# A change to a kernel

A Trainium2 kernel in raw Bass. Each change is traced through the code before it is run; then its result is given, and at the end why.

## The inputs

From the reference program:

~~~python
D_MODEL = 1024
BATCH = 1
SEQ = 256
DEPTH = 2
GRID_W = 64
CTX_LEN = 256
N_MIXERS = 3
N_MOD = 9
D_FF = 2816
MACARON_W = 0.5
NORM_EPS = 1e-6
NEG_INF = -1e9
DA_HEADS = 8
DA_HEAD_DIM = 64
DA_Q_BLOCK = 128
ROPE_BASE = 10000.0
ROPE_PAIRS = DA_HEAD_DIM // 4
NA_HEADS = 16
NA_HEAD_DIM = D_MODEL // NA_HEADS
NA_ROWS = 8
NA_COLS = 16
RW_HEAD = 64
RW_HEADS = D_MODEL // RW_HEAD
RW_DECAY_LORA = 64
RW_AAA_LORA = 64
RW_GATE_LORA = 160
RW_LN_EPS = 64e-5
RMS_EPS = 1e-6
Q_BLOCK = 128
MLA_HEADS = 4
MLA_NOPE = 64
MLA_ROPE = 32
MLA_V = 64
MLA_Q_LORA = 256
MLA_KV_LORA = 128
MLA_WIDTH = MLA_HEADS * MLA_V
ROPE_THETA = 10000.0
GDN_HEADS = 4
GDN_DK = 128
GDN_DV = 128
GDN_CONV = 4
GDN_CHUNK = 64
GDN_WIDTH = GDN_HEADS * GDN_DV
MOBA_HEADS = 4
MOBA_DH = 64
MOBA_BLOCK = 256
MOBA_TOPK = 3
MOBA_WIDTH = MOBA_HEADS * MOBA_DH
T5_BUCKETS = 32
T5_MAX_DIST = 2048
MIX_WIDTH = MLA_WIDTH + GDN_WIDTH + MOBA_WIDTH
IN_COLS = sum(IN_SIZES)
_drawn_inputs = setup_inputs
def setup_inputs(seed=0):
    out = dict(first_inputs(seed))
    for name, value in second_inputs(seed + 1).items():
        if name != "x":
            out[name + "_2"] = value
    return out
def setup_inputs(seed=0):
    import zlib
    import numpy as np
    out = dict(_drawn_inputs(seed))
    spreads = {}
    factors = {'da_subln_g': 3.15,
     'na_rpb': 5.884,
     'norm_w_2': 6.126,
     'mla_q_norm_2': 8.0,
     'mla_kv_norm_2': 8.0,
     'gdn_norm_w_2': 8.0,
     't5_table_2': 3.663,
     'final_norm_w_2': 2.808}
    for name, (base, spread) in spreads.items():
        noise = np.random.default_rng([zlib.crc32(name.encode()), seed]).standard_normal(out[name].shape)
        drawn = base * np.exp(spread * noise) if base else spread * noise
        out[name] = __import__('jax').numpy.asarray(drawn.astype(out[name].dtype))
    for name, factor in factors.items():
        out[name] = (out[name] * factor).astype(out[name].dtype)
    return out
~~~

## The kernel

This version passes the check below. Parts that the changes do not touch are left out, as marked.

~~~python
from contextlib import ExitStack, contextmanager
import numpy as np
import concourse.bass as bass
from concourse import mybir
F32 = mybir.dt.float32
F32R = mybir.dt.float32r
ALU = mybir.AluOpType
ACT = mybir.ActivationFunctionType
AX = mybir.AxisListType
P = 128
D = 1024
DC = D // P
CTX, SEQ = 256, 256
T = CTX + SEQ
TT = T // P
LAYERS = 2
N_MOD = 9
# ... lines 18 to 23 left out
ADA_HEAD = 5
# ... lines 25 to 44 left out
def _constants():
# ... lines 46 to 54 left out
    low = []
# ... lines 56 to 126 left out
        before = [t.n for t, _ in tallies]
# ... lines 128 to 139 left out
def build(nc, A, out, const, tab_dram, rows_dram):
    with ExitStack() as ctx:
        def sb(name, shape):
            return ctx.enter_context(nc.sbuf_tensor(name, shape, F32))
        def sem(name):
            return ctx.enter_context(nc.semaphore(name))
        banks = ctx.enter_context(nc.psum_tensor("banks", [P, 8, 512], F32))
        psum = [banks[:, b, :] for b in range(8)]
        hT = sb("hT", [P, DC, T])
        with nc.sbuf_tensor("scratch", [P, 2 * DC * T], F32) as scratch:
            pass
        uR = ctx.enter_context(nc.sbuf_tensor("uR", [P, 2, DC, T], F32R))
        with nc.sbuf_tensor("gR", [P, 2, F0, T], F32R) as gR:
            pass
        big = sb("big", [P, 24 * T])
        yT = sb("yT", [P, DC, T])
# ... lines 156 to 160 left out
        mod = sb("mod", [P, LAYERS, N_MOD * DC, 2])
        coefA = sb("coefA", [P, 6, DC, 2])
# ... lines 163 to 167 left out
        half = sb("half", [P, 2, T])
        rootR = ctx.enter_context(nc.sbuf_tensor("rootR", [P, 2, 2 * TT], F32R))
        identR = ctx.enter_context(nc.sbuf_tensor("identR", [P, P], F32R))
        with nc.sbuf_tensor("ada_buf", [P, 768 + DC * ADA_N], F32) as ada_buf:
# ... lines 172 to 306 left out
        vec_step = sem("vec_step")
# ... lines 308 to 318 left out
        n_ready = sem("n_ready")
# ... lines 320 to 505 left out
        FILLS = {"ffn00": 2, "da": 1, "ffn01": 2, "ffn10": 2, "na": 1}
        ADA_KS = (range(0, 5), range(5, DC))
# ... lines 508 to 525 left out
        def da_products():
            plan, uses, full, turn = {}, [0] * 8, 0, 0
            def take(key, bank=None, counted=1):
                nonlocal full, turn
                full += counted
                if bank is None:
# ... lines 532 to 537 left out
            for n in DA_STEPS:
                g, i = da_unit(n)
                if i is not None and n >= -4:
                    take(("unit", n))
                for what, after in (("stats", 3), ("spread", 4)):
                    h = da_head(n, after)
                    if h is not None:
# ... lines 545 to 572 left out
        def fill_parts(st, j):
            if st == "na":
# ... lines 575 to 583 left out
        for st in run:
# ... lines 585 to 587 left out
            elif st in ("da", "na"):
# ... lines 589 to 594 left out
        def _(sp):
# ... lines 596 to 645 left out
            for st in run:
# ... lines 647 to 663 left out
                elif st == "na":
# ... lines 665 to 722 left out
        def shape_of(st):
            return (CTX, [1]) if st in ("ffn11", "na") else (0, [0, 1])
        def triple(st, k):
            return ring3[:, 0 if k == 0 else 1 + k % 2] if st.startswith("ffn") else bigc[:, 3 * k:3 * k + 3, :]
        SUB = {"ffn00": (0, 0), "da": (0, 1), "ffn01": (0, 2), "ffn10": (1, 0), "na": (1, 1), "ffn11": (1, 2)}
# ... lines 728 to 730 left out
        def _(pe):
            gemm, small, opsum = Banks(0, 4), Banks(4, 2), Banks(6, 2)
            tl = {k: Tally() for k in ("u", "g", "w", "sq", "sum", "diag", "qkv", "v", "probn", "probT", "bias", "on",
                                       "vh", "aa", "ada", "adat", "p", "sq2", "half", "summed")}
            mm = nc.tensor.matmul
            def ada_mul(w, landed, value, o=psum[6], ks=range(DC)):
                if ks[0] == 0:
# ... lines 738 to 742 left out
                for k in ks:
# ... lines 744 to 746 left out
                if ks[-1] == DC - 1:
# ... lines 748 to 767 left out
            def fill_mul(st, j, o, ks=range(DC)):
                parts = fill_parts(st, j)
                if j == 0 and st in ADA_STAGES:
                    if ks[0] == 0:
                        ada_landed[0] += 16 * (FC // 2 + 1)
                        pe.wait_ge(ada_half[1], ada_landed[0])
                    ada_mul(chunks_of(parts), ada_half[0], ada_landed[0], o, ks)
                    return
                if ks[0] == 0:
                    fills[j].up(16 * len(parts))
                ada_mul(chunks_of(parts), fill_in[j], fills[j].now(), o, ks)
# ... lines 779 to 798 left out
            def spread(n, o=None, full=small_full):
                pe.wait_ge(diag_ready, tl["diag"].up())
                o = sbank() if o is None else o
# ... lines 802 to 805 left out
            def own_stats():
                o = sbank()
                for k in (4, 5, 6, 7, None):
                    if k is None:
# ... lines 810 to 812 left out
                    a = normsum if k is None else sqx[:, k, :]
                    for t in range(TT):
                        ins = mm(o[:, t * P:t * P + STAT_W], a[:, t * P:t * P + P], ones[:, 0:STAT_W],
                                 start=k == 4 and t == 0, stop=k is None and t == TT - 1)
# ... lines 817 to 820 left out
            def head_together(os, u0):
                w = weights(0, DC, 256)
                late = [x[:, 1, 0:DC * 256].rearrange("p (k n) -> p k n", k=DC) for x in (wh, wl)]
                def unit(k, j):
                    return product_step(os[j], both(late if j == 2 else w, k, slice(j % 2 * P, j % 2 * P + P)),
                                        both(u2, k, slice(0, T)), k == 0, k == DC - 1)
                for k in range(DC):
# ... lines 828 to 836 left out
                    if k == 3:
                        head_mul(3)
                        pe.wait_ge(w_half, tl["half"].up())
# ... lines 840 to 847 left out
            def last_sums():
                o, n = sbank(), tl["sq"].n
                tl["sq"].up(DC)
                for k in range(DC - 2, DC):
                    pe.wait_ge(sq_ready, n + k + 1)
                    for t in range(SEQ // P):
                        a = CTX + t * P
                        ins = mm(o[:, t * P:t * P + STAT_W], yT[:, k, a:a + P], ones[:, 0:STAT_W],
# ... lines 856 to 864 left out
            def postnorm(st, c0):
                total, last8 = triple(st, 0), triple(st, DC - 1)
                l, sub = SUB[st]
# ... lines 868 to 878 left out
                def gate(s):
                    return wide(coefG[:, 3 * l + sub, DC - 1, s:s + 1], STAT_W)
# ... lines 881 to 883 left out
                column_sums(0, total[:, 0], all_ones).then_inc(sums_full, 1)
                column_sums(1, total[:, 1], all_ones)
# ... lines 886 to 888 left out
                column_sums(3, total[:, 2], all_ones, True, False)
                pe.wait_ge(p_ready, tl["p"].up())
                column_sums(3, last8[:, 2], gate, False, True).then_inc(sums_full, 1)
                to, n = run[run.index(st) + 1], FILLS.get(st, 0)
# ... lines 893 to 895 left out
                o, turned = (psum[0], psum[1]) if to in ("da", "na") else (psum[6], psum[7])
# ... lines 897 to 907 left out
            def product3(o, parts):
                for n, (a, b, wait) in enumerate(parts):
                    if wait is not None:
# ... lines 911 to 917 left out
            def together(os, ws, rhs, waits, rhs2=None, joined=0):
                def unit(k, j):
                    return product_step(os[j], both(ws[j // 2], k, slice(j % 2 * P, j % 2 * P + P)),
# ... lines 921 to 935 left out
            def by_halves():
                pe.wait_ge(w_half, tl["half"].up())
                return [x[:, 0, :].rearrange("p (k n) -> p k n", k=DC) for x in (wh, wl)], (w_lo, tl["w"].up())
            def first_weights():
                w = weights(0, DC, 256)
                pe.wait_ge(w_half, tl["half"].up())
                return [w, [x[:, 1, 0:DC * 256].rearrange("p (k n) -> p k n", k=DC) for x in (wh, wl)]]
            def both(pair, *at):
                return [x[(slice(None), *at)] for x in pair]
            u2 = (uR[:, 0], uR[:, 1])
            g2 = (gR[:, 0], gR[:, 1])
            def out_proj(src, c0, kc, ready, r0, turned):
                def blocks(first, bs=range(4)):
                    for b in bs:
                        w = weights(b % 2, kc, P)
                        product3(gbank()[:, 0:T - c0],
                                 [(both(w, k, slice(0, P)), both(src, k, slice(c0, T)),
# ... lines 953 to 964 left out
            def da_heads():
# ... lines 966 to 980 left out
                for n in DA_STEPS:
                    g, i = da_unit(n)
                    if i is not None:
# ... lines 984 to 987 left out
                        if i < 4:
                            j = i % 2
                            if n >= -4:
                                product3(o, [(both(w, k, slice(j * P, j * P + P)), both(u2, k), None)
                                             for k in range(DC)]).then_inc(ga_full, 1)
                        else:
                            t = i - 4
                            product3(o[:, 0:256], [(both(u2, k, slice(t * P, t * P + P)), both(w, k), None)
# ... lines 996 to 1007 left out
                    if h is not None:
# ... lines 1009 to 1014 left out
                    if h is not None:
# ... lines 1016 to 1046 left out
                    if 0 <= k < DC:
                        pe.wait_ge(on_ready, tl["on"].up())
                        for j in range(2):
                            ins = product_step(os[j], both(w, k, slice(j * P, j * P + P)), both(u2, k), k == 0, k == DC - 1)
# ... lines 1051 to 1060 left out
            def na_heads():
# ... lines 1062 to 1072 left out
                for ins in together([*os[0:2], os[2][:, 0:SEQ], os[3][:, 0:SEQ]], ws, lambda k: both(u2, k),
                                    [u0 + 2 * (k + 1) for k in range(DC)], lambda k: both(u2, k, slice(CTX, T))):
# ... lines 1075 to 1077 left out
                for m in NA_STEPS:
# ... lines 1079 to 1084 left out
                    if i is not None and m >= -4:
# ... lines 1086 to 1090 left out
                        if i < 4:
                            a = CTX * (i // 2)
                            product3(o[:, 0:T - a], [(both(w, k, slice(i % 2 * P, i % 2 * P + P)), both(u2, k, slice(a, T)), None)
                                                     for k in range(DC)]).then_inc(ga_full, 1)
                        else:
                            t = i - 4
                            product3(o[:, 0:256], [(both(u2, k, slice(t * P, t * P + P)), both(w, k),
# ... lines 1098 to 1133 left out
                    if m in NA_KS:
                        k = NA_KS.index(m)
                        pe.wait_ge(on_ready, tl["on"].up())
                        for c_ in range(2):
                            ins = product_step(os[c_][:, 0:SEQ], both(w, k, slice(c_ * P, c_ * P + P)),
                                               both(u2, k, slice(CTX, T)), k == 0, k == DC - 1)
# ... lines 1140 to 1145 left out
            def hybrid(l):
# ... lines 1147 to 1170 left out
                for tok in HY_PE:
                    kind, *at_ = tok
                    if kind == "W":
# ... lines 1174 to 1176 left out
                        if b == 0:
                            late = HY_BLOCKS[1]
                            w[n] = weights(0, DC, 256)
                            if l == 0:
                                pe.wait_ge(w_half, tl["half"].up())
# ... lines 1182 to 1184 left out
                            def unit(k, c_):
                                return product_step(psum[c_][:, 0:SEQ], both(w[late if c_ == 2 else n], k, slice(c_ % 2 * P, c_ % 2 * P + P)),
                                                    both(u2, k, slice(CTX, T)), k == 0, k == DC - 1)
                            for k in range(DC):
# ... lines 1189 to 1191 left out
                                if l and k == DC // 2 - 2:
                                    pe.wait_ge(w_half, tl["half"].up())
# ... lines 1194 to 1209 left out
                        if n == 14:
                            ins = product3(o[:, j * width:j * width + width],
                                           [(both(u2, k, slice(CTX + j * P, CTX + j * P + P)), both(w[n], k), None)
                                            for k in range(DC)])
                        else:
                            a, e = (j * P, min(j * P + P, width))
                            ins = product3(o[0:e - a, j * SEQ:j * SEQ + SEQ],
                                           [(both(w[n], k, slice(a, e)), both(u2, k, slice(CTX, T)),
# ... lines 1218 to 1328 left out
                    elif kind == "Ms":
                        pe.wait_ge(we_done, last(l, HY_ACT, ("We", 0), ("We", 1)))
                        o = take(*tok)
                        for t in range(2):
                            for k in range(2):
                                mm(o[:, t:t + 1], half[:, 0, k * SEQ + t * P:k * SEQ + t * P + P], ones[:, 0:1],
                                   start=(k == 0), stop=(k == 1))
                        for t in range(2):
                            ins = mm(o[:, 2 + t:3 + t], half[:, 1, t * P:t * P + P], ones[:, 0:1], start=True, stop=True)
# ... lines 1338 to 1425 left out
                    elif kind == "O":
                        b, j = at_
                        cols = slice(j * P, j * P + P)
                        if b == 0:
# ... lines 1430 to 1433 left out
                            for k in (2 * j, 2 * j + 1):
                                for c_ in range(2):
                                    ins = product_step(w["two"][c_][:, 0:SEQ], both(w["out"], k, slice(c_ * P, c_ * P + P)),
                                                       both(u2, k, slice(CTX, T)), k == 0, k == DC - 1)
# ... lines 1438 to 1440 left out
                        if b == 1:
                            pe.wait_ge(*((w_lo, tl["w"].up()) if j else (w_half, tl["half"].up())))
# ... lines 1443 to 1452 left out
                        ins = product3(w["o"][:, a:a + SEQ],
                                       [(both(w["out"], k, cols), both(u2, k, slice(CTX, T)), None) for k in range(DC)])
# ... lines 1455 to 1481 left out
            for st in run:
                c0, streams = shape_of(st)
                if st.startswith("ffn"):
                    u0 = tl["u"].n
                    tl["u"].up(DC * len(streams))
                    def gates(first, carries, halves=False):
                        for s in range(2):
                            if s and first and st != run[0] and not carries:
                                ada_turn()
                            if first and s == 0:
# ... lines 1492 to 1494 left out
                                else:
                                    made = together(os, first_weights(), lambda k: both(u2, k, slice(c0, T)),
                                                    [u0 + len(streams) * (k + 1) for k in range(DC)],
# ... lines 1498 to 1508 left out
                            for a in range(1 if first else 0, 2):
# ... lines 1510 to 1512 left out
                                product3(o[:, 0:T - c0],
                                         [(both(w, k, slice(a * P, a * P + P)), both(u2, k, slice(c0, T)),
# ... lines 1515 to 1537 left out
                elif st in ("da", "na"):
# ... lines 1539 to 1542 left out
                    for b in range(1, 4):
                        w = weights(b % 2, DC, 256)
                        for j in range(2):
                            o = gbank()
                            product3(o[:, 0:T - c0], [(both(w, k, slice(j * P, j * P + P)), both(u2, k, slice(c0, T)), None)
# ... lines 1548 to 1569 left out
        def _(act):
# ... lines 1571 to 1574 left out
            def do(ins, *signals):
                ins.then_inc(act_step, 1)
                act.wait_ge(act_step, own.up())
                for s in signals:
                    act.sem_inc(s, 1)
            A_ = nc.scalar.activation
            def product(pool=None):
                pool = pool or gemm
                b, full, _ = pool.take()
                act.wait_ge(gemm_full if pool is gemm else small_full, full)
                return psum[b], (gemm_free if pool is gemm else small_free)[b - pool.first]
            def ada_load(n, i, h):
                l, c = divmod(n, N_MOD * D // ADA_N)
                ks = slice(ADA_KS[h][0], ADA_KS[h][-1] + 1)
                cols = slice(c * ADA_N, (c + 1) * ADA_N) if i is None else bass.ds(i * ADA_N + c * ADA_N, ADA_N)
                act.dma_start(adaw[ADA_HEAD - 1][:, ks, :], ada_cols[l][:, ks, cols]).then_inc(ada_half[h], 16)
# ... lines 1591 to 1595 left out
            def fill_bank(to):
                return psum[0] if to in ("da", "na") else psum[6]
# ... lines 1598 to 1604 left out
            def squares(ks):
                for k in ks:
                    act.wait_ge(h_ready, tl["h"].up())
                    A_(sqx[:, k, :], hT[:, k, :], ACT.Square).then_inc(sq_ready, 1)
            def scaled(l, sub, k, streams, src=None, *free):
                for s in streams:
                    a = slice(s * CTX, s * CTX + SEQ)
                    e = slice((s - streams[0]) * CTX, (s - streams[0]) * CTX + SEQ)
                    do(A_(yT[:, k, a], yT[:, k, a] if src is None else src[:, e], ACT.Copy,
                          scale=coefG[:, 3 * l + sub, k, s:s + 1]), *([*free, gy_ready] if s == streams[-1] else []))
            def scaled_and_squares(st, l, sub, k, streams, c0, src=None, *free):
                scaled(l, sub, k, streams, src, *free)
                do(A_(triple(st, k)[:, 1, c0:T], yT[:, k, c0:T], ACT.Square), sq2_ready)
# ... lines 1618 to 1631 stand in the diff
                act.wait_ge(w_in[s], tl["w0" if s == 0 else "w1"].up(32))
                tl["split"].up()
                do(A_(wh[:, s, 0:n], wraw[:, s, 0:n], ACT.Copy), w_hi)
            def lead_next():
                b = tl["split"].n
                if b < len(SIZES):
                    lead(b % 2, SIZES[b])
            def lead_tail():
                s = tl["split"].n % 2
                act.wait_ge(w_in[s], tl["w0" if s == 0 else "w1"].up(32))
                do(A_(wh[:, s, TAIL:SLOT], wraw[:, s, TAIL:SLOT], ACT.Copy), n0_tail)
            def lead_front(a, e, ready):
                s = tl["split"].n % 2
                if ready is w_hi:
# ... lines 1646 to 1661 left out
            def split_head(k, c0):
                act.wait_ge(head_ready, tl["head"].up())
                A_(uR[:, 0, k, c0:T], bigc[:, k, c0:T], ACT.Copy).then_inc(uh_ready, 1)
            def da_heads():
# ... lines 1666 to 1669 left out
                for n in DA_STEPS:
                    g, i = da_unit(n)
                    m = n + 1
                    if 0 <= m < len(items):
# ... lines 1674 to 1677 left out
                        for j, total in enumerate((sums1[:, m:m + 1], rsum[:, b, 0, 1:2])):
                            do(A_(prob[:, b, j, 0:nk], banks[:, 2 + 2 * b + j, 0:nk], ACT.Exp, bias=negm[:, b, 1, j:j + 1],
                                  accum_out=total), *([sc_free[b], exp_ready] if j else []))
                    if i is not None:
# ... lines 1682 to 1697 left out
                    if h is not None:
# ... lines 1699 to 1715 left out
            def na_heads():
                negm0, probn0, pv0 = tl["negm"].n, tl["probn"].n, tl["pv"].n
                for m in NA_STEPS:
# ... lines 1719 to 1728 left out
                    if i is not None:
# ... lines 1730 to 1762 left out
            def hybrid(l):
                for k in range(DC):
                    act.wait_ge(n_ready, tl["n"].up())
                    A_(uR[:, 0, k, CTX:T], yT[:, k, CTX:T], ACT.Copy).then_inc(uh_ready, 1)
# ... lines 1767 to 1774 left out
                for tok in HY_ACT:
# ... lines 1776 to 1784 left out
                    elif kind == "We":
# ... lines 1786 to 1800 left out
                        elif n == 1:
                            do(A_(ckv, o[:, 0:SEQ], ACT.Copy), free)
                            act.wait_ge(hg_full, HP[l, "St", 0][2])
                            do(A_(half[:, 0, :], cq, ACT.Square))
                            do(A_(half[:, 1, 0:SEQ], ckv, ACT.Square), we_done)
# ... lines 1806 to 1902 left out
                    elif kind == "Sq":
                        b = at_[0]
                        if b == 3:
                            for k in range(2 * b, 2 * b + 2):
                                act.wait_ge(h_ready, tl["h"].up())
                                do(A_(yT[:, k, CTX:T], hT[:, k, CTX:T], ACT.Square), sq_ready)
                            continue
                        act.wait_ge(h_ready, tl["h"].up(2))
                        pair = normsum[:, :].rearrange("p (a n) -> p a n", a=2) if b == 0 else yT[:, 2 * b:2 * b + 2, CTX:T]
                        do(A_(pair, hT[:, 2 * b:2 * b + 2, CTX:T], ACT.Square), sq_ready, sq_ready)
                    elif kind == "U":
# ... lines 1914 to 1921 left out
                        A_(uR[:, 0, k:k + 2, CTX:T], yc[:, k:k + 2, :], ACT.Copy).then_inc(uh_ready, 1)
# ... lines 1923 to 1952 left out
            for n in range(2):
                ada_out()
            lead_next()
            def head_shift():
                shift(0, 0, [0, 1], range(4))
                lead_next()
                for n in range(2):
                    ada_out()
                shift(0, 0, [0, 1], range(4, DC))
            for st in run:
                c0, streams = shape_of(st)
                if st in SUB:
                    l, sub = SUB[st]
# ... lines 1966 to 1972 stand in the diff
                    act.wait_ge(ada_full, tl["ada"].n + 1)
                    ada_load(tl["ada"].n + 1, None, 0)
                if st.startswith("ffn"):
                    w = T - c0
                    one = "p (a n) -> p a n"
                    for part, kc in enumerate((F0, FC - F0)):
                        carries = st in ADA_STAGES
                        ada, n0 = [(tl["ada"], 1)] if carries else [], tl["ada"].n
                        alone = [c0 > 0 and part == 0, c0 > 0]
                        def gate_pair(i, first, last):
                            for s in range(2):
                                o, _ = product()
                                act.wait_ge(g_ready, tl["g"].now())
                                tl["g"].up()
                                do(A_(half[:, s, 0:w], o[:, 0:w], ACT.Silu), silu_ready)
# ... lines 1988 to 1993 left out
                                do(A_(gR[:, 0, 2 * i + s:2 * i + s + 1, c0:T], half[:, s:s + 1, 0:w], ACT.Copy), gh_ready)
# ... lines 1995 to 1998 left out
                        with repeat(act, kc // 2 - sum(alone), (gemm, 4), (own, 6 + len(ada)), (tl["g"], 2), (tl["gm"], 2),
                                    (tl["w0"], 32), (tl["w1"], 32), (tl["split"], 2), *ada) as i:
                            for s in range(2):
# ... lines 2002 to 2004 left out
                                do(A_(half[:, s, 0:w], o[:, 0:w], ACT.Silu), silu_ready)
# ... lines 2006 to 2008 left out
                                do(A_(gR[:, 0, bass.ds(i * 2 + s + 2 * alone[0], 1), c0:T], half[:, s:s + 1, 0:w], ACT.Copy),
# ... lines 2010 to 2019 left out
                        if part == 0:
                            for b in range(DC):
                                o, free = product()
                                do(A_(yT[:, b:b + 1, c0:T], o[:, 0:w].rearrange(one, a=1), ACT.Copy), free)
# ... lines 2024 to 2027 left out
                    for k in range(DC):
# ... lines 2029 to 2039 left out
                        do(A_(triple(st, k)[:, 0, c0:T], yT[:, k, c0:T], ACT.Square), sq_ready)
                        if k < DC - 1:
                            scaled_and_squares(st, l, sub, k, streams, c0)
# ... lines 2043 to 2055 left out
                    last_scaled(l, sub, streams)
                    if FILLS.get(st) == 2:
                        ada_out(fill_bank(run[run.index(st) + 1]))
                elif st in ("da", "na"):
# ... lines 2060 to 2063 left out
                    for k in range(DC):
# ... lines 2065 to 2067 left out
                        if k == (5 if st == "na" else 2):
                            fill_load(st, [0])
                        A_(triple(st, k)[:, 0, c0:T], o[:, 0:T - c0], ACT.Square).then_inc(sq_ready, 1)
                        if k == DC - 1:
                            do(A_(yT[:, k, c0:T], o[:, 0:T - c0], ACT.Copy), free, y_copied)
                            lead_columns()
                        else:
                            scaled_and_squares(st, l, sub, k, streams, c0, o, free)
                    last_scaled(l, sub, streams)
# ... lines 2077 to 2083 left out
        def _(pool):
# ... lines 2085 to 2090 left out
            for st in run:
                c0, streams = shape_of(st)
# ... lines 2093 to 2095 left out
                if st in SUB:
                    c0 = CTX if st == "na" else c0
# ... lines 2098 to 2112 left out
        def _(dve):
            gemm, small = Banks(0, 4), Banks(4, 2)
            own = Tally()
            tl = {k: Tally() for k in ("root", "wide", "silu", "exp", "pv", "aa", "sq", "sq2", "copy", "gy", "split", "uh", "gh", "ada", "half", "sums",
                                       "tail", "cols", "landed0", "landed1")}
            V = nc.vector
            def do(ins, *signals):
                ins.then_inc(vec_step, 1)
                dve.wait_ge(vec_step, own.up())
                for s in signals:
                    dve.sem_inc(s, 1)
            def product(pool=None):
                pool = pool or gemm
                b, full, _ = pool.take()
                dve.wait_ge(gemm_full if pool is gemm else small_full, full)
                return psum[b], (gemm_free if pool is gemm else small_free)[b - pool.first]
# ... lines 2129 to 2138 left out
            def ada_partial(h):
# ... lines 2140 to 2142 left out
                for k in ADA_KS[h]:
                    for s in range(2):
                        total, w, by = ada_sum[:, s, :], adak[ADA_HEAD - 1][k], sc[:, k, s:s + 1]
                        if k == 0:
                            ins = V.tensor_scalar(total, w, by, None, ALU.mult)
                        else:
                            dve.wait_ge(vec_step, made[s])
                            ins = stt(total, w, by, total, ALU.mult, ALU.add)
# ... lines 2151 to 2155 left out
            def coef_in(l, sub, ks=slice(0, DC)):
                m = mod[:, l, (3 * sub + 1) * DC:(3 * sub + 2) * DC, :]
                do(stt(coefA[:, 3 * l + sub, ks], m[:, ks], 1.0, wide(v_norm(l, 2 * sub)[:, ks], 2), ALU.add, ALU.mult))
            def coef_out(l, sub):
                m = mod[:, l]
                do(stt(coefG[:, 3 * l + sub], m[:, (3 * sub + 2) * DC:(3 * sub + 3) * DC, :], 1.0 if sub == 1 else 0.5,
                       wide(v_norm(l, 2 * sub + 1), 2)))
# ... lines 2163 to 2176 left out
                                   ALU.mult, ALU.add), free, var_ready)
            def pair_variance():
                o, free = product(small)
                do(V.tensor_scalar(stat[:, 0, 8:10], o[:, 0:2], 1.0 / D, EPS, ALU.mult, ALU.add), free)
                o, free = product(small)
                do(stt(stat[:, 0, 6:8], o[:, 0:SEQ].rearrange("p (t n) -> p t n", n=P)[:, :, 0], 1.0 / D, stat[:, 0, 8:10],
                       ALU.mult, ALU.add), free, var_ready)
            def own_parts(c0):
                dve.wait_ge(root_ready, tl["root"].up())
                two_parts(4 + c0 // P, (T - c0) // P)
            def norm(to, c0, streams, k, rs):
                if to in SUB:
                    V.tensor_tensor(yT[:, k, c0:T], hT[:, k, c0:T], rs[:, 0:T - c0], ALU.mult).then_inc(n_ready, 1)
# ... lines 2190 to 2201 stand in the diff
                b = tl["split"].n + 1
                def plain(k):
                    do(V.tensor_tensor(yT[:, k, :], hT[:, k, :], rs, ALU.mult))
                plain(0)
                plain(1)
                ada_add()
                plain(2)
                plain(3)
                ada_add()
                coef_in(0, 0, slice(0, 4))
                dve.sem_inc(n_ready, 4)
                plain(4)
                plain(5)
                rest_next()
                low(to, [0, 1], 0)
                plain(6)
                low(to, [0, 1], 1)
                plain(7)
                low(to, [0, 1], 2)
                low(to, [0, 1], 3)
# ... lines 2222 to 2226 left out
                coef_in(0, 0, slice(4, DC))
                dve.sem_inc(n_ready, 4)
                for k in range(4, DC):
                    low(to, [0, 1], k)
                dve.sem_inc(free, 1)
            def first_norm(to, c0, streams, b):
                rs, free = product(small)
                for k in range(DC + 1):
                    if k < DC:
                        norm(to, c0, streams, k, rs)
                    if k:
                        low(to, streams, k - 1)
# ... lines 2239 to 2249 left out
            def rest_columns(b, j, *signals, ks=slice(0, DC)):
                def half_of(x):
                    return x[:, b % 2, :].rearrange("p (k n) -> p k n", k=DC)[:, ks, j * P:j * P + P]
                do(V.tensor_tensor(half_of(wl), half_of(wraw), half_of(wh).bitcast(F32), ALU.subtract), *signals)
            def rest_halves():
                b = tl["split"].n
                dve.wait_ge(n0_half, tl["half"].up())
# ... lines 2257 to 2262 left out
            def residual(st, c0, streams, chunk, to):
                l, sub = SUB[st]
                nt, old = (T - c0) // P, 4 + c0 // P
                total = triple(st, 0)
                feed = st.startswith("ffn")
                gates = coefG[:, 3 * l + sub, DC - 1, :]
                do(V.tensor_tensor(gate2[:, :, 1], gates, gates, ALU.mult))
                def summed(k):
                    dve.wait_ge(sq2_ready, tl["sq2"].up())
                    if k:
                        do(V.tensor_tensor(total[:, :, c0:T], total[:, :, c0:T], triple(st, k)[:, :, c0:T], ALU.add))
                for k in range(DC - 1):
# ... lines 2275 to 2284 left out
                    do(V.tensor_tensor(triple(st, k)[:, 2, c0:T], yT[:, k, c0:T], hT[:, k, c0:T], ALU.mult))
# ... lines 2286 to 2297 left out
                elif feed:
                    dve.wait_ge(n0_half, tl["half"].up())
# ... lines 2300 to 2303 left out
                do(V.tensor_tensor(triple(st, DC - 1)[:, 2, c0:T], yT[:, DC - 1, c0:T], hT[:, DC - 1, c0:T], ALU.mult), p_ready)
                tl["sq"].up(DC)
                if feed and c0:
                    dve.wait_ge(n0_half, tl["half"].up())
# ... lines 2308 to 2322 left out
                else:
                    dve.wait_ge(n1_half, tl["cols"].up())
                    rest_columns(b + 1, 0, ks=slice(0, DC // 2))
# ... lines 2326 to 2330 left out
                do(V.tensor_tensor(x, x, root, ALU.mult))
                do(stt(x, x, 1.0 / D, stat[:, 0, old:old + nt], ALU.mult, ALU.add))
                do(V.tensor_scalar(stat[:, 0, old:old + nt], x, EPS, None, ALU.max), var_ready)
                if feed and c0:
                    dve.wait_ge(w_hi, tl["split"].up())
                    rest_flat(b, SLOT // 2, SLOT, w_lo)
                else:
                    rest_columns(b + 1, 0, w_half, ks=slice(DC // 2, DC))
                b += 1
                r, free = product(small)
                scaled, added = [], []
                def scale(k):
                    if k == DC - 1:
# ... lines 2344 to 2349 stand in the diff
                    added.append(own.up())
                dve.wait_ge(root_ready, tl["root"].up())
                two_parts(old, nt)
                scale(0)
                add(0)
                if feed and c0:
                    dve.wait_ge(n1_half, tl["cols"].up())
                    rest_columns(b, 0, w_half)
# ... lines 2358 to 2368 stand in the diff
                    if k + 1 < DC:
                        add(k + 1)
                    if k + 2 < DC:
                        scale(k + 2)
                low(to, streams, DC - 1)
                dve.sem_inc(free, 1)
                dve.sem_inc(free2, 1)
                if FILLS.get(st) == 2:
                    ada_add(psum[1] if to in ("da", "na") else psum[7])
                if to not in JOINED:
                    dve.wait_ge(w_hi, tl["split"].up())
                    rest_columns(b, 1, w_lo)
            def split_heads(k, c0):
                dve.wait_ge(uh_ready, tl["uh"].up())
                V.tensor_tensor(uR[:, 1, k, c0:T], bigc[:, k, c0:T], uR[:, 0, k, c0:T].bitcast(F32),
                                ALU.subtract).then_inc(on_ready, 1)
            obank = [0]
            def da_heads():
                items = list(da_items())
                exp0, pv0 = tl["exp"].n, tl["pv"].n
                for n in DA_STEPS:
# ... lines 2390 to 2407 left out
                    if h is not None:
# ... lines 2409 to 2412 left out
                    if h is not None:
# ... lines 2414 to 2416 left out
                    if h is not None:
                        dve.wait_ge(root_ready, tl["root"].up())
                        two_parts(0, TT)
                    if i is not None:
# ... lines 2421 to 2425 left out
                        if j is not None:
                            x = bigc[:, 8 * (j // 2) + 2 * g + j % 2, CTX:T]
                            dve.wait_ge(qkv_ready, 4 * g + j + 1)
                            do(V.stream_shuffle(half[:, 0, 0:SEQ], x, SWAP16))
                            do(V.tensor_tensor(half[:, 0, 0:SEQ], half[:, 0, 0:SEQ], c("sin"), ALU.mult))
                            do(V.tensor_tensor(x, x, c("cos"), ALU.mult))
                            do(V.tensor_tensor(x, x, half[:, 0, 0:SEQ], ALU.add), rope_ready)
# ... lines 2433 to 2435 left out
                    if h is not None:
# ... lines 2437 to 2451 left out
            def na_heads():
# ... lines 2453 to 2475 left out
                for m in NA_STEPS:
# ... lines 2477 to 2500 left out
                    if i is not None:
# ... lines 2502 to 2510 left out
                    if m == NA_REST[0]:
                        dve.wait_ge(n0_half, tl["half"].up())
# ... lines 2513 to 2520 left out
            def hybrid(l):
# ... lines 2522 to 2550 left out
                for tok in HY_DVE:
# ... lines 2552 to 2636 left out
                    elif kind == "Xa":
                        a = slice(4 * at_[0], 4 * at_[0] + 4)
                        do(V.tensor_tensor(Xm[:, a, :], Ym[:, a, :], rep(c("low0"), GH), ALU.mult))
                        do(stt(Xm[:, a, :], Xm[:, a, :], -1.0, rep(ident, GH), ALU.mult, ALU.add), x0_ready)
                    elif kind == "Xt":
                        a = slice(4 * at_[0], 4 * at_[0] + 4)
# ... lines 2643 to 2645 left out
                    elif kind == "Lm":
                        m, t = at_
                        a = slice(4 * t, 4 * t + 4)
# ... lines 2649 to 2653 left out
                    elif kind == "P":
                        m, t = at_
                        a = slice(4 * t, 4 * t + 4)
# ... lines 2657 to 2693 left out
                    elif kind == "Mr":
# ... lines 2695 to 2697 left out
                        tmp = two(half[0:MLA_QK, 0, :])
# ... lines 2699 to 2701 left out
                    elif kind == "Mp":
                        o, free = product(hg_full, *tok)
                        do(V.tensor_tensor(half[64:96, 0, 0:SEQ], o[64:96, 0:SEQ], c("sin96")[64:96, :], ALU.mult), free)
                        do(V.tensor_tensor(half[64:96, 1, 0:SEQ], mk[64:96, 0, :], c("cos96")[64:96, :], ALU.mult))
                        do(V.tensor_tensor(mk[64:96, :, :], rep(half[64:96, 0, 0:SEQ], 4), rep(half[64:96, 1, 0:SEQ], 4),
# ... lines 2707 to 2732 left out
                    elif kind == "V":
                        k = at_[0]
                        dve.wait_ge(uh_ready, tl["uh"].up())
                        V.tensor_tensor(uR[:, 1, k:k + 2, CTX:T], yc[:, k:k + 2, :],
                                        uR[:, 0, k:k + 2, CTX:T].bitcast(F32), ALU.subtract).then_inc(u_ready, 1)
                    elif kind == "Ss":
                        b = at_[0]
                        dve.wait_ge(sq_ready, tl["sq"].up(4 if b == 1 else 2))
                        do(V.tensor_tensor(two(normsum), two(normsum), yT[:, 2 * b:2 * b + 2, CTX:T], ALU.add))
# ... lines 2742 to 2744 left out
                    elif kind == "Oe":
                        b = at_[0]
                        x = hT[:, 2 * b:2 * b + 2, CTX:T]
                        def weighted(k):
                            if l == LAYERS - 1:
                                do(V.tensor_scalar(bigc[:, k, CTX:T], hT[:, k, CTX:T], vec[:, 1, V_FIN + k:V_FIN + k + 1], None,
                                                   ALU.mult))
                        if b == 3:
                            for j in range(2):
                                k = 2 * b + j
                                o, free = product(hw_full, "O", b, j)
                                do(V.tensor_tensor(hT[:, k, CTX:T], hT[:, k, CTX:T], o[:, 0:SEQ], ALU.add), free, h_ready)
# ... lines 2757 to 2777 left out
            for k in range(DC):
                o, _ = product()
                copy = V.tensor_copy(hT[:, k, :], o[:, :])
# ... lines 2781 to 2789 left out
            for l in range(LAYERS):
                do(V.tensor_copy(mod[:, l], wide(vec[:, 1 + l, 0:N_MOD * DC], 2)))
            own_variance()
            dve.wait_ge(lam_in, 16)
            for j in range(2):
                do(V.tensor_tensor_reduce(half[:, 0, 0:64], lamv[:, 128 * j:128 * j + 64],
# ... lines 2796 to 2799 left out
            for st in run:
                c0, streams = shape_of(st)
                to = run[run.index(st) + 1] if st != run[-1] else None
                if st == run[0]:
                    head_norm(st)
                if st.startswith("ffn"):
# ... lines 2806 to 2808 left out
                    for part, kc in enumerate((F0, FC - F0)):
# ... lines 2810 to 2812 left out
                        def gate_pair(i, first, last):
                            for s in range(2):
# ... lines 2815 to 2817 left out
                                do(V.tensor_tensor(half[:, s, 0:w], half[:, s, 0:w], o[:, 0:w], ALU.mult),
# ... lines 2819 to 2825 left out
                                do(V.tensor_tensor(gR[:, 1, k:k + 1, c0:T], half[:, s:s + 1, 0:w],
# ... lines 2827 to 2831 left out
                        with repeat(dve, kc // 2 - sum(alone), (gemm, 4), (own, 6 + carries * (1 + 2 * DC)), (tl["silu"], 2), (tl["gh"], 2),
                                    (tl["split"], 2), *ada) as i:
                            for s in range(2):
# ... lines 2835 to 2837 left out
                                do(V.tensor_tensor(half[:, s, 0:w], half[:, s, 0:w], o[:, 0:w], ALU.mult),
# ... lines 2839 to 2842 left out
                                do(V.tensor_tensor(gR[:, 1, k, c0:T], half[:, s:s + 1, 0:w],
# ... lines 2844 to 2872 left out
                    def add(k):
# ... lines 2874 to 2880 left out
                        do(V.tensor_tensor(yT[:, k, c0:T], yT[:, k, c0:T], o[:, 0:w], ALU.add), free, y_added)
                    residual(st, c0, streams, add, to)
                elif st in ("da", "na"):
# ... lines 2884 to 2899 left out
                    residual(st, c0, streams, copied, to)
# ... lines 2901 to 2929 left out
~~~

## The check

Each version is built for the chip and then run in the instruction-level simulator with its race detector on. The run must end, and the outputs must be finite and agree with the reference within bounds. A version can fail by a data race, a semaphore race, a deadlock, NaN or inf, wrong values, a read of memory that it has not written, or a refusal by the build. The simulator fills memory that was never written with NaN and refuses most reads of bytes that still belong to an earlier tile. The race detector takes semaphore waits and drains, with what follows from them, as order. Queue order serves between TensorE's matmuls and transposes, except in the row-tile case below; on another engine it does not order a compute instruction's write after an earlier compute instruction's read, whatever the distance. It also counts as data races, when nothing orders them, two engines on one PSUM bank and 32-partition quadrant, reads included; two matmuls from different row tiles of one tiling mode into one bank and quadrant; and two Pool instructions in which different Q7 cores both read or both write the same 16 partitions, the cores being counted from each operand's start partition. A wait on an engine's compute instruction covers its earlier compute instructions. Most reads of SBUF or PSUM bytes last written under another tensor's name are refused, padding included.

## Change 1, to the kernel above

~~~diff
--- before.py
+++ after.py
@@ -1618,14 +1618,15 @@
             def last_scaled(l, sub, streams):
                 act.wait_ge(p_ready, tl["p"].up())
                 scaled(l, sub, DC - 1, streams)
-            def shift(l, sub, streams, ks=range(DC)):
+            def shift(l, sub, streams, ks=range(DC), raised=()):
                 for k in ks:
                     act.wait_ge(n_ready, tl["n"].up())
                     for s in streams:
                         a = slice(s * CTX, s * CTX + SEQ)
                         at_ = {"scale": coefA[:, 3 * l + sub, k, s:s + 1], "bias": mod[:, l, 3 * sub * DC + k, s:s + 1]}
-                        A_(uR[:, 0, k, a], yT[:, k, a], ACT.Identity, **at_)
-                        ins = A_(yT[:, k, a], yT[:, k, a], ACT.Identity, **at_)
+                        ins = A_(uR[:, 0, k, a], yT[:, k, a], ACT.Identity, **at_)
+                        if k not in raised:
+                            ins = A_(yT[:, k, a], yT[:, k, a], ACT.Identity, **at_)
                     ins.then_inc(uh_ready, 1)
             def lead(s, n=SLOT):
                 act.wait_ge(gemm_full, gemm.now())
@@ -1966,7 +1967,7 @@
                     if st == run[0]:
                         head_shift()
                     else:
-                        shift(l, sub, [0, 1] if st == "na" else streams)
+                        shift(l, sub, [0, 1] if st == "na" else streams, raised=(0,))
                     if st not in ADA_STAGES and FILLS.get(run[run.index(st) - 1]):
                         ada_out(fill_bank(st))
                 if st in ADA_STAGES:
@@ -2190,12 +2191,13 @@
                 else:
                     scale = vec[:, 0, V_NW + int(to[2]) * DC + k:V_NW + int(to[2]) * DC + k + 1]
                     stt(yT[:, k, CTX:T], hT[:, k, CTX:T], scale, rs[:, CTX - c0:T - c0]).then_inc(n_ready, 1)
-            def low(to, streams, k):
+            def low(to, streams, k, raised=None):
                 a = slice(CTX * streams[0], T)
                 if k == 1 and FILLS.get(run[run.index(to) - 1]) == 2:
                     dve.wait_ge(ada_full, tl["ada"].n + 2)
                 dve.wait_ge(uh_ready, tl["uh"].up())
-                V.tensor_tensor(uR[:, 1, k, a], yT[:, k, a], uR[:, 0, k, a].bitcast(F32),
+                whole = yT[:, k, a] if raised is None else raised[:, a]
+                V.tensor_tensor(uR[:, 1, k, a], whole, uR[:, 0, k, a].bitcast(F32),
                                 ALU.subtract).then_inc(u_ready, len(streams))
             def head_norm(to):
                 rs, free = product(small)
@@ -2344,6 +2346,13 @@
                         dve.wait_ge(gy_ready, tl["gy"].up())
                     V.tensor_tensor(yT[:, k, c0:T], yT[:, k, c0:T], r[:, 0:T - c0], ALU.mult).then_inc(vec_step, 1)
                     scaled.append(own.up())
+                half2 = half[:, 0, 0:T]
+                def raise_first(to, streams):
+                    l_, sub_ = SUB[to]
+                    for s in streams:
+                        a = slice(s * CTX, s * CTX + SEQ)
+                        do(V.tensor_scalar(half2[:, a], yT[:, 0, a], coefA[:, 3 * l_ + sub_, 0, s:s + 1],
+                                           mod[:, l_, 3 * sub_ * DC, s:s + 1], ALU.mult, ALU.add))
                 def add(k):
                     dve.wait_ge(vec_step, scaled[k])
                     V.tensor_tensor(hT[:, k, c0:T], hT[:, k, c0:T], yT[:, k, c0:T], ALU.add).then_inc(vec_step, 1)
@@ -2358,11 +2367,15 @@
                 rs, free2 = product(small)
                 for k in range(DC):
                     dve.wait_ge(vec_step, added[k])
-                    norm(to, c0, streams, k, rs)
+                    if k or to not in SUB:
+                        norm(to, c0, streams, k, rs)
+                    else:
+                        do(V.tensor_tensor(yT[:, 0, c0:T], hT[:, 0, c0:T], rs[:, 0:T - c0], ALU.mult), n_ready)
+                        raise_first(to, [0, 1] if to == "na" else streams)
                     if not k:
                         scale(1)
                     if k:
-                        low(to, streams, k - 1)
+                        low(to, streams, k - 1, half2 if k == 1 and to in SUB else None)
                     if k == JOINS and to in JOINED:
                         dve.wait_ge(w_hi, tl["split"].up())
                         rest_columns(b, 1, w_lo)
~~~

### Trace

1. The hunks in order.
 - ACT `shift`: new argument `raised`; for k in it only `uR[:, 0, k, a]` is written, the in-place write of `yT[:, k, a]` is dropped, and `uh_ready` is raised by the last uR write.
 - ACT stage loop: every SUB stage but `run[0]` passes `raised=(0,)`.
 - DVE `low`: optional source `raised[:, a]` in place of `yT[:, k, a]`.
 - DVE `residual`: `half2 = half[:, 0, 0:T]`, and `raise_first` writes it from `yT[:, 0]`, `coefA` and `mod`.
 - DVE loop: for k = 0 and `to in SUB` the norm goes through `do(..., n_ready)`, then `raise_first`; `low` of chunk 0 gets `half2`.

2. ACT signal. For chunk 0 with streams [0, 1] the queue holds uR[0:256] and uR[256:512], and the second carries `ins.then_inc(uh_ready, 1)`. A wait on it covers the first. One increment per chunk remains, so 8 per stage; DVE still waits one per `low`. With streams [1] the single uR write carries it. No count moved.

3. Does anyone still need the shifted `yT[:, 0]`? The printed readers after a shift are `low` and nothing on PE, whose products take `u2`. `low(…, 0)` now reads `half2` when called from `residual`. The danger is a SUB stage whose low parts come from elsewhere: `head_norm` or `first_norm`, both calling `low` without `raised`. `head_norm` pairs with `head_shift`, which calls `shift(0, 0, [0, 1], range(4))` with empty `raised`; that matches.

4. `first_norm` would give unshifted yT minus shifted uR, hence wrong values, if it served a SUB stage. Its call is left out, and so is the list `run`. The printed facts on order: `shape_of` gives ffn01 and ffn10 `(0, [0, 1])`, while ffn11 and the hybrid work on CTX:T. The hybrid's residual adds update `hT` only in CTX:T, and its last layer multiplies by `V_FIN`. `FILLS` for ffn01 is 2, feeding the stage after it through `low`'s chunk-1 wait. The second program in the inputs follows the first and drops its own x. All this fits ffn00, da, ffn01, ffn10, na, ffn11, then two hybrids. Each SUB stage but the head then follows a SUB stage, which ends in `residual`. `first_norm` is left for the second hybrid, where ACT uses its own copy loop and no shift.

5. Stream ranges. ffn10 to na: residual has c0 = 0 and streams [0, 1]; `raise_first` takes [0, 1]; ACT shifts [0, 1]; `low` reads 0:512. All 512 columns of half2 are written. na to ffn11: c0 = 256, streams [1]; raise writes half2[256:512], `low` uses a = 256:512, and `raised[:, a]` indexes the same columns. ffn00 to da, da to ffn01 and ffn01 to ffn10 use [0, 1] throughout. ffn11 to a hybrid: `to not in SUB`, so old `norm` and `None`. No unwritten column is read.

6. Counts on `vec_step`. Before the loop, scale(0) and add(0) each raise it and record `own.up()`. At k = 0: wait added[0]; norm by `do`, +1 and waited; raise, +1 or +2, each waited; then scale(1) records the next value. `added` and `scaled` hold totals taken at emission, so later waits include the extra increments. None of this lies inside `repeat`, whose `(own, 6 + ...)` strides stay right.

7. `n_ready`. Formerly `then_inc`, now `dve.sem_inc(n_ready, 1)` after a wait on the norm's completion. It comes before norm(1) is issued, so the values are still reached in chunk order, and ACT's first wait sees chunk 0 complete. The written value is the same expression as `norm` for SUB.

8. Is yT[:, 0] visible to `raise_first`? The Trainium skill's Vector page warns that a same-engine read after a write needs a semaphore; `do` waits on `vec_step` before the first tensor_scalar, which supplies it. ACT reads yT[:, 0] at the same time, but two reads of SBUF do not race and ACT no longer writes there. DVE's next write to chunk 0 lies in a later stage, behind ACT's product copies.

9. Are coefA and mod ready? ACT read exactly these elements, `coefA[:, 3 * l + sub, 0]` and `mod[:, l, 3 * sub * DC]`, gated by nothing but `n_ready` of chunk 0. The printed writers are DVE's: `coef_in` through `do`, and the mod copies through `do`. The body of `ada_add` is left out, so whether its mod write is waited on is unseen. For coefA, `do` closes the DVE hazard. For mod the many `do` waits earlier in `residual`, such as the one after `total` and `var_ready`, cover earlier DVE instructions in any case, unless the write sits just before the loop.

10. Who else holds `half[:, 0]`? In an FFN, ACT writes Silu there and reads it for gR, signalling `gh_ready`; DVE waits on that and reads half through its subtract before the down product and residual. Attention's printed uses of half are DVE's own (`stream_shuffle`, via `do`). The printed PE reads of half are in the hybrid, after all SUB stages. So at `raise_first` the old readers are finished. Left-out Pool and na lines cannot be judged.

11. The later overwriting of half. low(0) reads half2 and raises `u_ready`. In the next FFN, ACT's Silu waits for `gemm_full` in `product`; PE's first products wait in `together` for `u0 + len(streams) * (k + 1)`, first for chunk 0. The chain low(0), PE, ACT orders the write after the read. In da, DVE rewrites half after several `do` waits on later DVE instructions, which cover low(0).

12. half2 to low(0): each raise is waited on by `do` before scale(1), so the read is clean. There is one SBUF tensor input in tensor_scalar with two fp32 [P, 1] pointer scalars of the same dtype, all starting at partition 0. The argument form matches `V.tensor_scalar(..., 1.0 / D, EPS, ALU.mult, ALU.add)`. No new storage, and half has its own name.

13. Values. ACT computes scale·y + bias with one rounding into F32R; DVE may round twice. The low part is DVE's value minus the high part, so high + low equals DVE's value to fp32 rounding. Any difference between the engines is absorbed.

14. Weighing. No printed line yields a fault. The riskiest new access is DVE's write of half[:, 0] during the residual, closed behind it by `gh_ready` and ahead of it by `u_ready` then `gemm_full`. The residual doubts are the hidden `run` order and call site of `first_norm` (wrong values if it serves a SUB stage), and unseen users of half. The forecast is a pass.

Verdict before the run: it passes the check (chance of passing: 85 in 100).

### Result

The version passed the check.

## Why change 1 passed

A near version failed with a data race:

~~~text
RaceCondition: Single-core race (core 0)
WRITE(scratch) without proper synchronization with prior op WRITE(uR) which is Activation instruction #234, but this WRITE is only synchronized with Activation instructions through #229.
Prior Instruction I-11913 : ACT Activation wait:S[n_ready]>=9 out=[dt.float32r@uR_set:[[8192, 128], [1, 256]]] in=[dt.float32@yT_set:[[4096, 128], [1, 256]], dt.float32@mod_set+48:[[288, 128], [1, 1]], dt.float32@coefA_set+16:[[96, 128], [1, 1]], 0] func=ActivationFunctionType.Identity 
[cut]
~~~

From that version to this one:

~~~diff
--- before.py
+++ after.py
@@ -2347,9 +2347,10 @@
                     V.tensor_tensor(yT[:, k, c0:T], yT[:, k, c0:T], r[:, 0:T - c0], ALU.mult).then_inc(vec_step, 1)
                     scaled.append(own.up())
+                half2 = half[:, 0, 0:T]
                 def raise_first(to, streams):
                     l_, sub_ = SUB[to]
                     for s in streams:
                         a = slice(s * CTX, s * CTX + SEQ)
-                        do(V.tensor_scalar(total[:, 0, a], yT[:, 0, a], coefA[:, 3 * l_ + sub_, 0, s:s + 1],
+                        do(V.tensor_scalar(half2[:, a], yT[:, 0, a], coefA[:, 3 * l_ + sub_, 0, s:s + 1],
                                            mod[:, l_, 3 * sub_ * DC, s:s + 1], ALU.mult, ALU.add))
                 def add(k):
@@ -2375,5 +2376,5 @@
                         scale(1)
                     if k:
-                        low(to, streams, k - 1, total[:, 0] if k == 1 and to in SUB else None)
+                        low(to, streams, k - 1, half2 if k == 1 and to in SUB else None)
                     if k == JOINS and to in JOINED:
                         dve.wait_ge(w_hi, tl["split"].up())
~~~

The weak spot is where chunk 0's raised value is kept. `do(V.tensor_tensor(yT[:, 0, c0:T], ...), n_ready)` frees ACT to start `A_(uR[:, 0, k, a], ...)` while DVE is still in `raise_first`, so the holding buffer must share no bytes with `uR`. `half2 = half[:, 0, 0:T]` meets that: `half` is entered with `sb("half", [P, 2, T])` and kept for the whole kernel.

The near version wrote `total[:, 0, a]`. For an FFN, `total` is `ring3[:, 0]`. The message calls that write `WRITE(scratch)`, and `scratch` is opened and closed just before `uR` is entered, at the same 2 * DC * T elements per partition, so the two share an address. The prior op is ACT's write at the start of `uR_set`, behind `n_ready>=9`, with `coefA_set+16`: the first chunk of the second stage, subindex 1, which is da. DVE was ordered only through Activation #229, the write is #234. The DVE instruction is cut from the message, but the only write in which the two versions differ is the `tensor_scalar` in `raise_first`, and with it moved to `half` the check passes. The rule comes from the check: two engines' writes of the same bytes need a semaphore wait or drain, or what follows from them, between them.

`half` is also free in time. FFN readers finish behind `gh_ready` and DVE's own waits. The next FFN's Silu follows `low`, `u_ready`, PE and `gemm_full`.

On a chip. No chip run of this version is shown, and a pass in the simulator leaves that open.

The trace in hindsight. The forecast was right. Steps 10 to 12 decided it: they trace earlier and later users of `half` and the read in `low`. The trace never mentions the `scratch` and `uR` overlap, the hazard the near version met. Step 12's "half has its own name" is true, but a name alone does not show separate bytes; the allocation does. Step 4 rested on left-out lines for the stage order and the `first_norm` call. The message confirms da as the second stage: `n_ready` rises by 8 in ffn00, then the wait for 9 comes with `coefA_set+16`. The pass settles the checker's side of the other doubts: no `first_norm` call spoils the values, and no unseen user of `half` races.

To carry over. When a value moves to a borrowed buffer, check by allocation, not by name, whether it shares bytes with what another engine writes as soon as the signal just raised lets it go on, and trace the buffer's last reader and next writer.
